# A change to a kernel

A Trainium2 kernel in raw Bass. Each change is traced through the code before it is run; then its result is given, and at the end why.

## The inputs

From the reference program:

~~~python
D_MODEL = 1024
BATCH = 1
SEQ = 1024
DEPTH = 1
HEAD_DIM = 64
BLK = 128
CONV_CH = D_MODEL // 4
CONV_K = 31
SWA_HEADS = 4
SWA_KV_HEADS = 2
SWA_WINDOW = 128
RET_HEADS = 4
RET_QK = 64
RET_V = 128
NSA_HEADS = 4
NSA_CMP_LEN = 32
NSA_CMP_STRIDE = 16
NSA_CMP_HIDDEN = 256
NSA_SLC_LEN = 64
NSA_TOPN = 8
NSA_WINDOW = 512
NSA_FORCE = 1e4
N_EXPERTS = 64
TOP_K = 6
N_GROUPS = 8
TOPK_GROUPS = 4
D_EXPERT = D_MODEL // 4
ROUTE_SCALE = 2.5
MOE_BLK = 128
N_BRANCH = 4
ALPHA = (2 * DEPTH) ** 0.25
BETA = (8 * DEPTH) ** -0.25
LN_EPS = 1e-5
NEG_INF = -1e30
IN_WIDTHS = (
    2 * CONV_CH,
    SWA_HEADS * HEAD_DIM, SWA_KV_HEADS * HEAD_DIM, SWA_KV_HEADS * HEAD_DIM,
    RET_HEADS * RET_QK, RET_HEADS * RET_QK, RET_HEADS * RET_V, RET_HEADS * RET_V,
    NSA_HEADS * HEAD_DIM,
    HEAD_DIM, HEAD_DIM, HEAD_DIM, HEAD_DIM, HEAD_DIM, HEAD_DIM,
    3 * NSA_HEADS,
    N_BRANCH * D_MODEL,
)
kernel_name = 'hybrid_conv_swa_retention_nsa_moe_deepnorm'
~~~

The reference program's inputs, by name, type and shape:

~~~text
x: float32 [1, 1024, 1024]
w_in: float32 [1, 1024, 7308]
conv_dw: float32 [1, 31, 256]
conv_db: float32 [1, 256]
conv_ln_g: float32 [1, 256]
conv_ln_b: float32 [1, 256]
swa_sink: float32 [1, 4]
ret_gn_g: float32 [1, 512]
ret_gn_b: float32 [1, 512]
nsa_pe_k: float32 [1, 32, 64]
nsa_w1_k: float32 [1, 2048, 256]
nsa_w2_k: float32 [1, 256, 64]
nsa_pe_v: float32 [1, 32, 64]
nsa_w1_v: float32 [1, 2048, 256]
nsa_w2_v: float32 [1, 256, 64]
p_conv: float32 [1, 256, 1024]
p_swa: float32 [1, 256, 1024]
p_ret: float32 [1, 512, 1024]
p_nsa: float32 [1, 256, 1024]
w_out: float32 [1, 1024, 1024]
ln1_g: float32 [1, 1024]
ln1_b: float32 [1, 1024]
router_w: float32 [1, 64, 1024]
router_b: float32 [1, 64]
moe_wg: float32 [1, 64, 1024, 256]
moe_wu: float32 [1, 64, 1024, 256]
moe_wd: float32 [1, 64, 256, 1024]
sh_wg: float32 [1, 1024, 256]
sh_wu: float32 [1, 1024, 256]
sh_wd: float32 [1, 256, 1024]
ln2_g: float32 [1, 1024]
ln2_b: float32 [1, 1024]
~~~

## The kernel

This version passes the check below. Parts that the changes do not touch are left out, as marked.

~~~python
from contextlib import ExitStack
import numpy as np
import concourse.bass as bass
from concourse import mybir
F32, F32R, I32 = mybir.dt.float32, mybir.dt.float32r, mybir.dt.int32
ALU, ACT, AX = mybir.AluOpType, mybir.ActivationFunctionType, mybir.AxisListType
P = 128
D = 1024
S = 1024
KD = D // P
NT = S // P
HALF = 512
CONV_K, CONV_C = 31, 2
DH = 64
NCMP, CMP_LEN, CMP_STRIDE, CMP_HID = 63, 32, 16, 256
NSLC, SLC = 16, 64
E, NG, TOPG, TOPK, FE = 64, 8, 4, 6, 256
EG = E // NG
ALPHA = float(2 ** 0.25)
EPS = 1e-5
ROUTE = 2.5
BIG = 1e33
NEG = -1e30
SLOPES = [2.0 ** -(i + 1) for i in range(8)]
# ... lines 25 to 30 stand in the diff
            'sh_wg', 'sh_wu', 'sh_wd', 'ln2_g', 'ln2_b']
O_CONV, O_SQ, O_SK, O_SV, O_RQ, O_RK, O_RV, O_RG, O_NQ = 0, 512, 768, 896, 1024, 1280, 1536, 2048, 2560
O_KC, O_KS, O_VS, O_KW, O_VW, O_GT, O_MG = 2816, 2944, 3008, 3072, 3136, 3200, 3212
def constants():
    q = np.arange(P)[:, None].astype(np.float64)
    out = {}
    out['ident'] = np.eye(P)
    j = np.arange(1024)[None, :]
    d = q + 896 - j
    out['dist_sel'] = np.where(d >= 0, d, BIG)
    j = np.arange(640)[None, :]
    d = q + 512 - j
    out['dist_win'] = np.where((d >= 0) & (d < 512), d, BIG)
    j = np.arange(256)[None, :]
    d = q + 128 - j
# ... lines 46 to 85 left out
def chunk_list():
# ... lines 87 to 94 left out
    gates = [('merge', (j, b), one(O_MG + b * D + j * P)) for j in range(KD) for b in range(4)]
# ... lines 96 to 107 left out
def attention_pairs():
# ... lines 109 to 111 left out
    for n in range(NT):
        for c in range(2):
            nsa.append(dict(kind='win', n=n, c=c, heads=(2 * c, 2 * c + 1), b0=max(0, n - 4), nb=min(n + 1, 5)))
            nsa.append(dict(kind='sel', n=n, c=c, heads=(2 * c, 2 * c + 1), b0=0, nb=n + 1))
# ... lines 116 to 124 left out
def schedule():
    items = []
    for q in range(5):
        items += [('xt', g) for g in range(4 * q, min(4 * q + 4, 16))]
        if q:
            items.append(('mm', q - 1))
    state = dict(q=4, fill=0, pv=0)
    last = 4 * NCH
    def adv(n):
        for _ in range(n):
            if state['q'] < last:
                items.append(('mm', state['q']))
# ... lines 137 to 139 left out
    def fill(kind, *a):
        items.append(('fill', state['fill'], kind, a))
        state['fill'] += 1
    upto(WHERE['ret_q', 0])
    items.append(('conv_h',))
    for k in range(CONV_K):
        items.append(('tap', k))
        adv(2 if k % 3 == 0 else 1)
    adv(2)
    for c in ('conv_mean', 'conv_var', 'conv_out'):
        items.append((c,))
        adv(4)
    def retention(p):
        items.append(('ret_a', p, 0))
        for n in range(NT):
            adv(1)
            if n + 1 < NT:
                items.append(('ret_a', p, n + 1))
            items.append(('ret_b', p, n))
        items.append(('ret_norm', p))
# ... lines 160 to 163 left out
        items.append(('ret_store', p))
# ... lines 165 to 173 left out
    def attention(pairs, rate):
        debt = 0.0
        waiting = []
        def product():
            pr, blocks = waiting.pop()
            items.append(('pv', state['pv'], pr['p'], blocks))
            pr['last_pv'] = state['pv']
            state['pv'] += 1
            if pr['c'] == 1 and pr['kind'] != 'win' and blocks[-1] == pr['nb'] - 1:
                items.append(('out', pr['kind'], pr['n']))
        def both(what, k):
            for e in range(2):
                items.append((what, 2 * pairs[k]['p'] + e))
        for k in range(-1, len(pairs) + 1):
            if k + 1 < len(pairs):
                pr = pairs[k + 1]
                if pr['kind'] == 'sel' and pr['c'] == 0:
                    items.append(('sel_table', pr['n']))
                items.append(('score', pr['p']))
# ... lines 193 to 199 left out
            if k >= 1:
# ... lines 201 to 204 left out
                for g, blocks in enumerate(groups):
# ... lines 206 to 213 left out
                    waiting.append((prev, blocks))
# ... lines 215 to 225 left out
    for l in range(0, CMP_LEN, HID_STEP):
        items.append(('hidden', l))
        adv(1)
    items.append(('hidden_t',))
    adv(1)
    items.append(('compress',))
    adv(1)
    for n in range(NT):
        items.append(('cmp_score', n))
# ... lines 235 to 247 left out
        self.eng, self.sem, self.n = eng, sem, 0
# ... lines 249 to 252 left out
def front(nc, d, c_ap, c_at, yt, gates, y_done, half_merged, wo_in, piece_in, sem, keep):
    with ExitStack() as ctx:
        work_at = (nc.sbuf_base + 31) // 32 * 32
        def sb(name, shape, dt=F32):
            return ctx.enter_context(nc.sbuf_tensor(name, shape, dt))
# ... lines 258 to 262 left out
        x_hi, x_lo = sb('x_hi', [P, KD, S], F32R), sb('x_lo', [P, KD, S], F32R)
# ... lines 264 to 266 left out
        reg_a_at = nc.sbuf_base
# ... lines 268 to 287 left out
        bank = [ctx.enter_context(nc.psum_tensor(f'a_bank{i}', [P, HALF], F32)) for i in range(8)]
# ... lines 289 to 296 left out
        x_nat = view(reg_a, 0, NT, D)
# ... lines 298 to 344 left out
        W = work_at
        work = [nc.alloc_sbuf_tensor_at(f'work{i}', [P, KD * S], F32, offset=W + 4 * KD * S * i)[:, :] for i in range(2)]
        merged, w_out = (w.rearrange('p (k s) -> p k s', k=KD) for w in work)
        at = lambda name, shape, kb, dt=F32R: nc.alloc_sbuf_tensor_at(name, shape, dt, offset=W + 2 * 4 * KD * S + 1024 * kb)
        y_hi = [at('y_hi0', [P, 10, HALF], 0), None]
        p_raw, p_hi, p_lo = [at('p_raw0', [P, 10, P], 20, F32)], [at('p_hi0', [P, 10, P], 25)], [at('p_lo0', [P, 10, P], 30)]
        p_raw.append(at('p_raw1', [P, 10, P], 35, F32))
        Z = lambda name, shape, kb, dt=F32R: nc.alloc_sbuf_tensor_at(name, shape, dt, offset=reg_a_at + 1024 * kb)
        y_lo = [Z(f'y_lo{h}', [P, 10, HALF], 20 * h) for h in range(2)]
        y_hi[1] = Z('y_hi1', [P, 10, HALF], 40)
        p_hi.append(Z('p_hi1', [P, 10, P], 60))
        p_lo.append(Z('p_lo1', [P, 10, P], 65))
# ... lines 357 to 387 left out
        def _(sp):
# ... lines 389 to 395 left out
            def load_first(part):
                ks = slice(4 * part, 4 * part + 4)
                for dst, src, width in CHUNKS[0][2]:
                    sp.dma_start(w_raw[:, 0, ks, dst:dst + width],
                                 d['w_in'][0, 512 * part:512 * part + 512, src:src + width].rearrange(
                                     '(k p) n -> p k n', p=P)).then_inc(w_in_s[0] if part else w_first_in, 16)
# ... lines 402 to 464 left out
        def _(pool):
# ... lines 466 to 478 left out
            def split(c):
# ... lines 480 to 486 left out
                pool.tensor_tensor(w_lo[:, c % 2, :, :], w_raw[:, c % 2, :, :], w_hi[:, c % 2, :, :].bitcast(F32),
                                   ALU.subtract).then_inc(w_lo_ready, 1)
            for item in SCHEDULE:
                if item[0] == 'mm' and item[1] % 4 == 3 and item[1] // 4 + 2 < NCH:
                    split(item[1] // 4 + 2)
# ... lines 492 to 524 left out
            for j in range(1, KD):
                pool.wait_ge(p_hi_ready, j)
                pool.tensor_tensor(p_lo[j % 2][:, :, :], p_raw[j % 2][:, :, :], p_hi[j % 2][:, :, :].bitcast(F32),
                                   ALU.subtract).then_inc(p_lo_ready, 1)
        @block.tensor
        def _(pe):
            def quarter(q):
                c, h, part = q // 4, q // 2 % 2, q % 2
# ... lines 533 to 540 left out
                if part == 0 and c >= 1:
                    pe.wait_ge(half_out, 2 * c + h - 1)
                for k in range(4 * part, 4 * part + 4):
                    cols = slice(h * HALF, (h + 1) * HALF)
                    for j, (w, x) in enumerate(((w_hi, x_hi), (w_hi, x_lo), (w_lo, x_hi))):
                        ins = pe.matmul(bank[h][:, :], w[:, c % 2, k, :], x[:, k, cols],
                                        start=(k == 0 and j == 0), stop=(k == KD - 1 and j == 2))
                if part == 1:
# ... lines 549 to 736 left out
            for j in range(KD):
# ... lines 738 to 740 left out
                for h in range(2):
                    if j:
                        pe.wait_ge(half_merged, 2 * j + h - 1)
                    for b, (lo, hi) in enumerate(SPLIT):
# ... lines 745 to 748 left out
                        for c in range(lo, hi):
                            for i, (w, y) in enumerate(((p_hi, y_hi), (p_hi, y_lo), (p_lo, y_hi))):
                                ins = pe.matmul(bank[4 * h + b][:, :], w[j % 2][:, c, :], y[h][:, c, :],
                                                start=c == lo and i == 0, stop=c == hi - 1 and i == 2)
                        ins.then_inc(y_done, 1)
        @block.scalar
        def _(act):
            order = Order(act, act_order)
            def half(c, h):
# ... lines 758 to 777 left out
                if kind == 'kskw':
                    cols = slice(h * HALF, (h + 1) * HALF)
                    act.activation(k_slc[0:64, cols], bank[h][0:64, :], ACT.Copy)
                    act.activation(k_win[64:128, cols], bank[h][64:128, :], ACT.Copy).then_inc(half_out, 1)
                    return
                f, kw = (ACT.Tanh, dict(scale=0.5)) if kind in ('conv_gate', 'gate') else (ACT.Copy, {})
                act.activation(home(c, h), bank[h][:, :], f, **kw).then_inc(half_out, 1)
            for item in SCHEDULE:
                what = item[0]
                if item == ('xt', 4):
                    act.wait_ge(w_first_in, 16 * len(CHUNKS[0][2]))
                    act.activation(w_hi[:, 0, 0:4, :], w_raw[:, 0, 0:4, :], ACT.Copy).then_inc(w_first_hi, 1)
                if item == ('xt', 8):
                    act.wait_ge(w_in_s[0], raw_total(0))
                    act.activation(w_hi[:, 0, 4:8, :], w_raw[:, 0, 4:8, :], ACT.Copy).then_inc(w_hi_ready, 1)
                if item == ('mm', 2):
                    act.wait_ge(w_in_s[1], raw_total(1))
                    act.activation(w_hi[:, 1, :, :], w_raw[:, 1, :, :], ACT.Copy).then_inc(w_hi_ready, 1)
# ... lines 796 to 800 left out
                elif what == 'xt':
# ... lines 802 to 804 left out
                    act.activation(x_hi[:, k, h * HALF:(h + 1) * HALF], bank[2 + g % 4][:, :], ACT.Copy
# ... lines 806 to 816 left out
                elif what == 'ret_a':
# ... lines 818 to 823 left out
                    act.activation(v_n[:, s, :, :], T[:, 0:2 * P], ACT.Copy)
                    act.activation(RET[pair]['g'][:, :, n * P:(n + 1) * P],
                                   T[:, 2 * P:4 * P].rearrange('p (e c) -> p e c', e=2), ACT.Copy).then_inc(ret_v_out, 1)
# ... lines 827 to 832 left out
                elif what == 'fill':
# ... lines 834 to 841 left out
                    elif kind == 'gate':
                        act.activation(gate_n[:, :, :], B[:, 0:96].rearrange('p (n g) -> p n g', n=NT), ACT.Copy, scale=0.5,
# ... lines 844 to 856 left out
                    act.activation(out, src, ACT.Copy).then_inc(fill_out, 1)
                elif what == 'out':
# ... lines 859 to 864 left out
                    act.activation(out_t[:, n % 2], bank[7][:, 256 * (n % 2):256 * (n % 2) + 256], ACT.Copy
# ... lines 866 to 883 left out
                elif what == 'hidden_t':
                    act.wait_ge(hid_t_done, 1)
                    act.activation(hid[:, :, 0:NCMP],
                                   bank[2][:, 0:256].rearrange('p (j c) -> p j c', j=4)[:, :, 0:NCMP], ACT.Copy
                                   ).then_inc(hid_out, 1)
                elif what == 'compress':
                    act.wait_ge(cmp_done, 1)
                    act.activation(k_cmp[:, 0:NCMP], bank[3][:, 0:NCMP], ACT.Copy)
                    act.activation(v_cmp[0:NCMP, :], bank[4][0:NCMP, 0:DH], ACT.Copy).then_inc(cmp_out, 1)
# ... lines 893 to 898 left out
            def p_high(j):
# ... lines 900 to 902 left out
                act.activation(p_hi[j % 2][:, :, :], p_raw[j % 2][:, :, :], ACT.Copy).then_inc(p_hi_ready, 1)
            for i, (a, b, cols) in enumerate(PIECES):
# ... lines 905 to 909 left out
                act.activation(y_hi[i // 4][:, a:b, :], y_raw(a, b, cols), ACT.Copy).then_inc(y_hi_ready, 1)
# ... lines 911 to 913 left out
        def _(dve):
# ... lines 915 to 918 left out
            for item in SCHEDULE:
                what = item[0]
                if item == ('xt', 4):
                    dve.wait_ge(w_first_hi, 1)
                    dve.tensor_tensor(w_lo[:, 0, 0:4, :], w_raw[:, 0, 0:4, :], w_hi[:, 0, 0:4, :].bitcast(F32),
                                      ALU.subtract).then_inc(w_first_lo, 1)
                if item == ('xt', 8):
                    dve.wait_ge(w_hi_ready, 1)
                    dve.tensor_tensor(w_lo[:, 0, 4:8, :], w_raw[:, 0, 4:8, :], w_hi[:, 0, 4:8, :].bitcast(F32),
                                      ALU.subtract).then_inc(w_lo_ready, 1)
                if item == ('mm', 2):
                    dve.wait_ge(w_hi_ready, 2)
                    dve.tensor_tensor(w_lo[:, 1, :, :], w_raw[:, 1, :, :], w_hi[:, 1, :, :].bitcast(F32),
                                      ALU.subtract).then_inc(w_lo_ready, 1)
                if what == 'xt':
# ... lines 934 to 937 left out
                    dve.tensor_tensor(x_lo[:, k, cols], bank[2 + g % 4][:, :], x_hi[:, k, cols].bitcast(F32),
                                      ALU.subtract).then_inc(x_lo_ready, 1)
# ... lines 940 to 959 left out
                elif what == 'conv_mean':
                    dve.wait_ge(conv_mean_done, 1)
                    for h in range(2):
                        cols = slice(h * HALF, (h + 1) * HALF)
                        order.after(dve.tensor_tensor(conv_y[:, :, cols], conv_y[:, :, cols],
                                                      bcast(bank[2 + h][:, :], 1, 2), ALU.subtract))
# ... lines 966 to 1011 left out
                elif what == 'ret_norm':
# ... lines 1013 to 1023 left out
                    for e in range(2):
                        for n in range(NT):
                            j, blk = e * NT + n, R['v'][:, e, n * P:(n + 1) * P]
                            ins = dve.tensor_scalar(blk, blk, o_mv[:, j, 0:1], o_rstd[:, j:j + 1], ALU.subtract,
# ... lines 1028 to 1086 left out
                elif what == 'fill' and item[2] == 'pe':
                    dve.wait_ge(fill_out, item[1] + 1)
                    src = kcvc.rearrange('p (i l) -> p l i', l=CMP_STRIDE)
                    for part in range(2):
                        rows = slice(CMP_STRIDE * part, CMP_STRIDE * (part + 1))
                        dve.tensor_tensor(z_cmp[:, rows, 0:NCMP], src[:, :, part:part + NCMP],
                                          bcast(pe_t[:, rows], 2, NCMP), ALU.add).then_inc(z_ready, 1)
                elif what == 'cmp_score':
# ... lines 1095 to 1107 left out
                    dve.tensor_tensor(t, t, bcast(c_max[:, :], 2, NCMP), ALU.subtract).then_inc(cmax_done, 1)
# ... lines 1109 to 1129 left out
            dve.tensor_tensor(p_lo[0][:, :, :], p_raw[0][:, :, :], p_hi[0][:, :, :].bitcast(F32), ALU.subtract
                              ).then_inc(p_lo_first, 1)
            for i, (a, b, cols) in enumerate(PIECES):
# ... lines 1133 to 1140 left out
                dve.tensor_tensor(y_lo[i // 4][:, a:b, :], y_raw(a, b, cols), y_hi[i // 4][:, a:b, :].bitcast(F32), ALU.subtract
# ... lines 1142 to 1161 left out
def back(nc, d, c_at, merged, w_out, work, rings_at, half_merged, wo_in, piece_in, consts_moe, x1d, acc, acc_odd, slots, x1, out, sem):
    with ExitStack() as ctx:
        def sb(name, shape, dt=F32):
            return ctx.enter_context(nc.sbuf_tensor(name, shape, dt))
        x1_n = x1[:, 0:NT * D].rearrange('p (n d) -> p n d', d=D)
        x1_t = x1[:, NT * D + NU * D:2 * NT * D].rearrange('p (t k c) -> p t k c', t=NU, c=P)
        spare = x1[:, 2 * NT * D:2 * NT * D + 2048]
        scores = sb('scores', [P, NT, E])
        cst, rb = sb('e_const', [P, consts_moe.shape[1]]), sb('rb', [P, E])
        sh_at = (nc.sbuf_base + 31) // 32 * 32
        sh = sb('sh', [P, 6144])
        assert nc.sbuf_base == sh_at + 4 * 6144
        late_at = (nc.sbuf_base + 31) // 32 * 32
        x1_late = sb('x1_late', [P, NT - NU, KD, P])
        assert nc.sbuf_base == late_at + 4 * (NT - NU) * D
        turned_x1 = lambda t: x1_t[:, t, :, :] if t < NU else x1_late[:, t - NU, :, :]
        bank = [ctx.enter_context(nc.psum_tensor(f'e_bank{i}', [P, HALF], F32)) for i in range(8)]
# ... lines 1179 to 1185 left out
        norm1 = sb('norm1', [P, 2 * D])
        g1, b1 = norm1[:, 0:D], norm1[:, D:2 * D]
        hidden, silu, u_sb = (norm1[:, 512 * i:512 * (i + 1)].rearrange('p (s f) -> p s f', s=2) for i in range(3))
        hid_t = [a.rearrange('p (j c) -> p j c', j=2) for a in (norm1[:, 1536:1792], work[:, 2048:2304])]
        n_blk, end_blk, le, ek = (norm1[:, 1792 + 64 * i:1792 + 64 * (i + 1)] for i in range(4))
        r_nat, r_t = x1_n[0:E, NT - 1, :], sb('r_t', [P, KD, E])
        eps = sb('b_eps', [P, 1])
        stats, mv, sd = sb('ln_stats', [P, 2, 2, 6]), sb('ln_mv', [P, 2, 2]), sb('ln_sd', [P, 2])
        w_gu = nc.alloc_sbuf_tensor_at('w_gu', [P, 4, 2, KD, FE], F32, offset=rings_at)
        w_d = nc.alloc_sbuf_tensor_at('w_d', [P, 4, 2, D], F32, offset=rings_at + 4 * 2 * KD * S)
        w4 = lambda i: work[:, 2048 * i:2048 * (i + 1)].rearrange('p (s c) -> p s c', s=2)
        x_g, y_out, s_row = w4(0), w4(2), w4(3)
        s_acc = y_out
        tail_gu = w_gu[:, 0, :, :, :].rearrange('p m k f -> p (m k f)').rearrange('p (k f) -> p k f', k=KD)
        tail_d = w_gu[:, 1, 0, :, :].rearrange('p k f -> p (k f)').rearrange('p (k n) -> p k n', k=2)
        d_hi, d_lo, h_hi, h_lo = (nc.alloc_sbuf_tensor_at(name, [P, 2, n], F32R, offset=sh_at + at) for name, n, at in (
# ... lines 1202 to 1208 stand in the diff
            (sh_at + 20 * D, spare_at))]
        x_gt = work[:, 2048:4096].rearrange('p (s k c) -> p s k c', s=2, c=P)
        wo_hi = nc.alloc_sbuf_tensor_at('wo_hi', [P, 4, D], F32R, offset=rings_at + 4 * 2 * KD * S)
        wo_lo = nc.alloc_sbuf_tensor_at('wo_lo', [P, 4, D], F32R, offset=rings_at + 4 * 4 * D)
# ... lines 1213 to 1219 stand in the diff
        small = lambda at, width: spare[:, 1536 + at:1536 + at + width]
        biased, t8, cand, cut, key = small(0, E), small(64, E), small(128, E + 2), small(194, E + 2), small(260, E)
        gs, cut_g, top_g, top, g_sum = small(324, 12), small(336, 12), small(348, 8), small(356, 8), small(364, 1)
        key_top, gate6 = small(366, 8), small(374, TOPK)
        steps = work[:, 0:512].rearrange('p (e s) -> p e s', s=8)
        entry, place = sb('entry', [P, NT, TOPK, 2], I32), sb('place', [P, NT, TOPK], I32)
        table, ends = sb('table', [1, 2 * MAXB + 1], I32), sb('ends', [1, E], I32)
        words = sb('words', [1, MAXB - 2], I32)
        table_f = work[0:1, 3072:3072 + 2 * MAXB]
        row_gate = sb('row_gate', [P, 2])
        idx, idx_out = sb('idx', [P, 2], I32), sb('idx_out', [P, 2], I32)
        rows2 = x1[:, NT * D:2 * NT * D].rearrange('p (n d) -> p n d', d=D)
        tail_t = u_sb.rearrange('p s (j c) -> p s j c', j=2)
        scale, shift = sb('ln2_scale', [P, NT]), sb('ln2_shift', [P, NT])
        e_in, s_gu_done = sem('early_in'), sem('s_gu_done')
        x_in = acc_row_in = piece_in
        ln_in, id_in = sem('ln_in'), sem('id_in')
        r_tr, r_ready, c_order, eps_set = sem('r_tr'), sem('r_ready'), sem('c_order'), sem('b_eps_set')
        mix_done, xa_ready, mv_done, sd_done, pre_read, x1_done = (sem('mix_done'), sem('xa_ready'), sem('mv_done'),
                                                                   sem('sd_done'), sem('pre_read'), sem('x1_done'))
        x1_tr, x1_t_out, router_done, x1_stored = sem('x1_tr'), sem('x1_t_out'), sem('router_done'), sem('x1_stored')
        scored, tail_in = sem('scored'), sem('tail_in')
        wo_hi_ready, wo_lo_ready, m_hi_ready, m_lo_ready = (
            sem(n) for n in ('wo_hi_ready', 'wo_lo_ready', 'm_hi_ready', 'm_lo_ready'))
        d_hi_ready, d_lo_ready, h_hi_ready = sem('d_hi_ready'), sem('d_lo_ready'), sem('h_hi_ready')
# ... lines 1245 to 1252 stand in the diff
        s_silu, s_h, s_ht, s_ht_out, s_down, s_y, s_acc_ready = (
            sem(n) for n in ('s_silu', 's_h', 's_ht', 's_ht_out', 's_down', 's_y', 's_acc_ready'))
        acc_in = [sem('acc_in0'), sem('acc_in1')]
        x_scaled, acc_rest, last_done = sem('x_scaled'), sem('acc_rest'), sem('last_done')
        w_gu_in, w_d_in = ([sem(f'{n}{i}') for i in range(4)] for n in ('w_gu_in', 'w_d_in'))
        gathered = [sem('gathered0'), sem('gathered1')]
        gu_landed, d_landed, gu_blocks, d_blocks = sem('gu_landed'), sem('d_landed'), sem('gu_blocks'), sem('d_blocks')
        idx_ready, gate_ready, xt_done, xgt_ready, sg_ready, h_ready, ht_done, ht_ready, \
            y_act, gathers, so_ready = (
                sem(n) for n in ('idx_ready', 'gate_ready', 'xt_done', 'xgt_ready', 'sg_ready',
                                 'h_ready', 'ht_done', 'ht_ready', 'y_act', 'gathers', 'so_ready'))
        scale_done, normed, gained = sem('scale_done'), sem('normed'), sem('gained')
        ln_in2, mv_done2, sd_done2, row_done, out_stored = (
            sem(n) for n in ('ln_in2', 'mv_done2', 'sd_done2', 'row_done', 'out_stored'))
        block = ctx.enter_context(nc.Block())
        CREDIT = ((gu_blocks, 2), (d_blocks, 2), (h_ready, 2), (ht_done, 2), (y_act, 1), (xt_done, 1),
                  (ht_ready, 1), (so_ready, 1))
        def trips(eng):
            eng.wait_ge(tab_ready, 1)
            return eng.value_load(table[0:1, 2 * MAXB:2 * MAXB + 1], min_val=1, max_val=MAXB // 2 - 4)
        def expert_of(eng, b):
            return eng.value_load(table[0:1, bass.ds(b, 1)], min_val=0, max_val=E - 1)
# ... lines 1275 to 1281 stand in the diff
        def _(sp):
            def load_up(e, s):
                for m, name in enumerate(('moe_wg', 'moe_wu')):
                    sp.dma_start(w_gu[:, s, m, :, :].rearrange('p k f -> p (k f)'),
                                 d[name][0, bass.ds(e, 1)].rearrange('a (p k) f -> p (a k f)', k=KD)
                                 ).then_inc(w_gu_in[s], 16)
            def load_down(e, s):
                sp.dma_start(w_d[:, s, :, :].rearrange('p k f -> p (k f)'),
                             d['moe_wd'][0, bass.ds(e, 1)].rearrange('a (p k) f -> p (a k f)', k=2)
                             ).then_inc(w_d_in[s], 16)
            def up_landed(s, turn):
                sp.wait_ge(w_gu_in[s], 32 * turn + 32)
                sp.sem_inc(gu_landed, 1)
            def down_landed(s, turn):
                sp.wait_ge(w_d_in[s], 16 * turn + 16)
                sp.sem_inc(d_landed, 1)
            def blocks_until(e):
                return sp.value_load(ends[0:1, bass.ds(e, 1)], min_val=0, max_val=MAXB)
            def step(k, s, turn):
                if not isinstance(k, int) or k + 3 < E:
                    sp.wait_ge(gu_blocks, blocks_until(k - 1) + 2)
                    load_up(k + 3, (s + 3) % 4)
                if not isinstance(k, int) or k + 1 < E:
                    up_landed((s + 1) % 4, turn + (s + 1) // 4)
                if not isinstance(k, int) or 2 <= k < E - 2:
# ... lines 1307 to 1312 left out
            sp.dma_start(g1, d['ln1_g'].broadcast_to([P, D])).then_inc(ln_in, 16)
            sp.dma_start(b1, d['ln1_b'].broadcast_to([P, D])).then_inc(ln_in, 16)
# ... lines 1315 to 1320 left out
            for i, name in enumerate(('sh_wg', 'sh_wu')):
                sp.dma_start(s_gu[:, :, i * FE:(i + 1) * FE], d[name][0].rearrange('(k p) f -> p k f', p=P)
# ... lines 1323 to 1355 left out
            for k in range(E - 4, E):
                step(k, k % 4, k // 4)
                if k == E - 3:
                    sp.wait_ge(gu_blocks, blocks_until(E - 4) + 2)
                    for i, name in enumerate(('sh_wg', 'sh_wu')):
                        sp.dma_start(tail_gu[:, :, i * FE:(i + 1) * FE], d[name][0].rearrange('(k p) f -> p k f', p=P)
                                     ).then_inc(tail_in, 16)
                if k == E - 2:
                    sp.wait_ge(gu_blocks, blocks_until(E - 3) + 2)
                    sp.dma_start(tail_d, d['sh_wd'][0].rearrange('(k p) n -> p k n', p=P)).then_inc(tail_in, 16)
                    sp.dma_start(g2, d['ln2_g'].broadcast_to([P, D])).then_inc(ln_in2, 16)
                    sp.dma_start(b2, d['ln2_b'].broadcast_to([P, D])).then_inc(ln_in2, 16)
            sp.wait_ge(d_blocks, 2 * n + 4)
            sp.wait_ge(scattered[0], 16 * n + 32)
# ... lines 1370 to 1380 left out
        def _(pool):
            def gather(s, blk):
                pool.wait_ge(idx_ready, blk + 1)
                if not isinstance(blk, int) or blk >= 2:
                    pool.wait_ge(xt_done, blk)
                pool.sem_inc(gathers, 1)
                pool.indirect_dma_start(out=x_g[:, s, :], out_offset=None, in_=x1d[:, :],
                                        in_offset=bass.IndirectOffsetOnAxis(ap=idx[:, s:s + 1], axis=0),
# ... lines 1389 to 1395 left out
            def merged_low(t):
                pool.wait_ge(m_hi_ready, t + 1)
                cols = slice(t * P, (t + 1) * P)
                pool.tensor_tensor(m_lo[:, :, cols], merged[:, 4:8, cols], m_hi[:, t % 2, :, :].bitcast(F32), ALU.subtract
# ... lines 1400 to 1405 left out
            pool.dma_start(slots.rearrange('(p c) w -> p (c w)', p=P),
                           slots_sb[:, 0:NT * E, :].rearrange('p c w -> p (c w)')).then_inc(zero_in, 16)
# ... lines 1408 to 1410 left out
            pool.dma_start(x1d[S:S + P, :], zero).then_inc(zero_in, 16)
            pool.dma_start(acc[S:S + P, :], zero).then_inc(scattered[0], 16)
            pool.dma_start(acc_odd[S:S + P, :], zero).then_inc(scattered[1], 16)
            for t in range(NT):
                pool.dma_start(acc_odd[t * P:(t + 1) * P, :], zero).then_inc(zero_in, 16)
            def place_rows(n):
                pool.wait_ge(placed, n + 1)
                for i in range(TOPK):
                    pool.indirect_dma_start(out=slots[:, :],
                                            out_offset=bass.IndirectOffsetOnAxis(ap=place[:, n, i:i + 1], axis=0),
# ... lines 1421 to 1424 left out
            pool.wait_ge(zero_in, 16 * NT + 32)
# ... lines 1426 to 1453 left out
            def body(b, s, i, ahead=True):
# ... lines 1455 to 1458 left out
                pool.wait_ge(scattered[s], 16 * i + 16)
                pool.sem_inc(gathers, 1)
                pool.indirect_dma_start(out=(acc, acc_odd)[s][:, :], out_offset=bass.IndirectOffsetOnAxis(ap=idx_out[:, s:s + 1], axis=0),
                                        in_=y_out[:, s, :], in_offset=None, bounds_check=S - 1, oob_is_err=False,
                                        compute_op=ALU.add
                                        ).then_inc(scattered[s], 16)
# ... lines 1465 to 1471 left out
            pool.wait_ge(scattered[0], 16 * n + 32)
            pool.wait_ge(scattered[1], 16 * n + 32)
# ... lines 1474 to 1482 left out
        def _(pe):
# ... lines 1484 to 1504 left out
            def shared_up(t, part=None):
                s = t % 2
                if t >= 2 and part != 1:
                    pe.wait_ge(s_silu, t - 1)
                for k in range(KD) if part is None else range(4 * part, 4 * part + 4):
                    ins = pe.matmul(bank[s][:, :], turned_x1(t)[:, k, :], (s_gu if t < NU else tail_gu)[:, k, :], start=k == 0,
                                    stop=k == KD - 1)
                if part != 0:
# ... lines 1513 to 1524 left out
                for h in range(2):
                    for j in range(2):
                        ins = pe.matmul(bank[2 + h][:, :], hid_t[t % 2][:, j, :], s_d[:, j, h * HALF:(h + 1) * HALF],
                                        start=j == 0, stop=j == 1)
                ins.then_inc(s_down, 1)
            def turn(blk, s, count):
                pe.wait_ge(gathered[s], count)
                if not isinstance(blk, int) or blk >= 1:
                    pe.wait_ge(xgt_ready, blk)
                for k in range(KD):
                    ins = pe.transpose(bank[4 + k // 4][:, (k % 4) * P:(k % 4 + 1) * P],
                                       x_g[:, s, :].rearrange('p (c k) -> p k c', k=KD)[:, k, :], ident)
                ins.then_inc(xt_done, 1)
            def up(blk, s, e, part):
                if part == 0:
# ... lines 1540 to 1556 stand in the diff
                                        start=k == 0, stop=k == KD - 1)
                if part == 1:
                    ins.then_inc(gu_blocks, 1)
            def down(b, s):
                pe.wait_ge(d_lo_ready, 2 * b + 2)
                pe.wait_ge(ht_ready, b + 2)
                pe.wait_ge(y_act, b + 1)
                for h in range(2):
                    cols = slice(h * HALF, (h + 1) * HALF)
                    for j in range(2):
                        for i, (x, w) in enumerate(((h_hi, d_hi), (h_hi, d_lo), (h_lo, d_hi))):
                            ins = pe.matmul(bank[2 + h][:, :], x[:, j, :], w[:, j, cols], start=j == 0 and i == 0,
                                            stop=j == 1 and i == 2)
                ins.then_inc(d_blocks, 1)
            def counts(n):
# ... lines 1572 to 1662 left out
            for part in range(2):
                up(0, 0, e_first, part)
# ... lines 1665 to 1684 left out
            pe.wait_ge(words_ready, 1)
# ... lines 1686 to 1691 left out
            tail_turn(4)
            pe.wait_ge(y_act, 2 * n + 3)
            tail_down(4)
            shared_up(6)
            tail_turn(5)
            tail_down(5)
            shared_up(7)
            tail_turn(6)
            tail_down(6)
            tail_turn(7)
            tail_down(7)
        @block.scalar
        def _(act):
            def turned(blk, s):
# ... lines 1706 to 1716 stand in the diff
                act.activation(silu[:, s, :], bank[s][:, 0:FE], ACT.Silu).then_inc(sg_ready, 1)
            def x1_turned(t):
                act.wait_ge(x1_tr, t + 1)
                for h in range(2):
                    ins = act.activation(turned_x1(t)[:, 4 * h:4 * h + 4, :],
                                         bank[4 + h][:, :].rearrange('p (k c) -> p k c', k=4), ACT.Copy)
                ins.then_inc(x1_t_out, 1)
            def scored_rows(t):
                act.wait_ge(router_done, t + 1)
                act.activation(scores[:, t, :], bank[6][:, t * E:(t + 1) * E], ACT.Sigmoid).then_inc(scored, 1)
            def shared_gated(t):
                s = t % 2
                act.wait_ge(s_gu_done, t + 1)
                if t >= 2:
                    act.wait_ge(s_h, t - 1)
                act.activation(silu[:, s, :], bank[s][:, 0:FE], ACT.Silu)
                act.activation(u_sb[:, s, :], bank[s][:, FE:2 * FE], ACT.Copy).then_inc(s_silu, 1)
            def merged_high(t):
                if t >= 2:
                    act.wait_ge(mix_done, t - 1)
                act.activation(m_hi[:, t % 2, :, :], merged[:, 4:8, t * P:(t + 1) * P], ACT.Copy).then_inc(m_hi_ready, 1)
# ... lines 1738 to 1740 left out
            for k in range(4):
                act.activation(wo_hi[:, k, :], w_out[:, 4 + k, :], ACT.Copy).then_inc(wo_hi_ready, 1)
            merged_high(1)
            act.wait_ge(r_tr, 1)
            act.activation(r_t[:, :, :], bank[7][:, :].rearrange('p (k e) -> p k e', e=E), ACT.Copy).then_inc(r_ready, 1)
            act.wait_ge(eps_set, 1)
            for t in range(NT):
                act.wait_ge(x_in[t], 32)
                act.activation(x1_n[:, t, :], x1_n[:, t, :], ACT.Copy, scale=ALPHA).then_inc(xa_ready, 1)
# ... lines 1750 to 1764 left out
            for t in range(NU):
# ... lines 1766 to 1769 left out
                act.activation(hid_t[t % 2], bank[4][:, 0:2 * P].rearrange('p (j c) -> p j c', j=2), ACT.Copy
                               ).then_inc(s_ht_out, 1)
                if t + 1 < NU:
                    shared_gated(t + 1)
                act.activation(x1_n[:, NU + t, :], x1_n[:, NU + t, :], ACT.Copy, scale=ALPHA).then_inc(x_scaled, 1)
                if t >= 2:
                    act.wait_ge(acc_in[s], 16 * (t // 2))
                act.activation(s_row[:, s, :], x1_n[:, t, :], ACT.Copy, scale=ALPHA)
                act.wait_ge(s_down, t + 1)
                for h in range(2):
                    ins = act.activation(s_acc[:, s, h * HALF:(h + 1) * HALF], bank[2 + h][:, :], ACT.Copy)
                ins.then_inc(s_y, 1)
            turned(0, 0)
            n = trips(act)
# ... lines 1784 to 1790 stand in the diff
                act.wait_ge(s_gu_done, t + 1)
                act.activation(silu[:, t % 2, :], bank[t % 2][:, 0:FE], ACT.Silu).then_inc(s_silu, 1)
            def tail_turned(t):
                act.wait_ge(s_ht, t + 1)
                act.activation(tail_t[:, t % 2, :, :], bank[6 + t % 2][:, 0:2 * P].rearrange(
                    'p (j c) -> p j c', j=2), ACT.Copy).then_inc(s_ht_out, 1)
            def down_high(b, e):
                act.wait_ge(d_landed, e + 1)
                act.wait_ge(d_blocks, b + 2)
                for j in range(2):
                    act.activation(d_hi[:, j, :], w_d[:, bass.ds(e & 3, 1), j, :].rearrange('p a f -> p (a f)'), ACT.Copy
                                   ).then_inc(d_hi_ready, 1)
            def body(b, s, i, ahead1=True, ahead=True):
                w = word_of(act, b)
                down_high(b, w & 63)
                act.wait_ge(ht_done, b + 3)
                act.activation(h_hi, bank[6][:, 0:2 * P].rearrange('p (j c) -> p j c', j=2), ACT.Copy
                               ).then_inc(h_hi_ready, 1)
                if ahead1:
                    gated(b + 1, 1 - s)
                else:
                    tail_gated(NU)
                if ahead:
# ... lines 1814 to 1820 stand in the diff
                act.activation(y_out[:, s, HALF:D], bank[3][:, :], ACT.Copy).then_inc(y_act, 1)
            act.wait_ge(words_ready, 1)
            turned(1, 1)
            with act.Fori(0, n) as i:
                for s in range(2):
                    body(2 * i + s, s, i)
            body(2 * n, 0, n, ahead=False)
            body(2 * n + 1, 1, n, ahead1=False, ahead=False)
            def deviation(t):
                act.wait_ge(mv_done2, t + 1)
                act.activation(sd[:, t % 2:t % 2 + 1], mv[:, t % 2, 1:2], ACT.Sqrt, bias=eps[:, 0:1]).then_inc(sd_done2, 1)
            def normal(t):
                act.wait_ge(scale_done, t + 1)
                act.activation(rows2[:, t, :], rows2[:, t, :], ACT.Identity, scale=scale[:, t:t + 1],
# ... lines 1835 to 1858 left out
        def _(dve):
# ... lines 1860 to 1864 left out
            def normed1(t):
# ... lines 1866 to 1879 left out
                X(dve.tensor_scalar(row, row, mv[:, s, 0:1], sd[:, s:s + 1], ALU.subtract, ALU.mult))
# ... lines 1881 to 1920 left out
            for k in range(4):
                dve.wait_ge(wo_hi_ready, k + 1)
                dve.tensor_tensor(wo_lo[:, k, :], w_out[:, 4 + k, :], wo_hi[:, k, :].bitcast(F32), ALU.subtract
# ... lines 1924 to 1952 left out
            X(dve.tensor_tensor(ek[:, 1:2], const('row'), ek[:, 1:2], ALU.subtract))
# ... lines 1954 to 1960 left out
            def slot_word(column, slot):
                return slots_sb[:, bass.ds(slot.with_bounds(min_val=0, max_val=(NT + 1) * E - 1), 1), column:column + 1].rearrange(
                    'p a w -> p (a w)')
            def take_idx(blk, s, slot):
                if not isinstance(blk, int) or blk >= 2:
                    dve.wait_ge(xt_done, blk)
                dve.tensor_copy(idx[:, s:s + 1], slot_word(0, slot)).then_inc(idx_ready, 1)
            def take_gate(blk, s, slot):
                if not isinstance(blk, int) or blk >= 2:
                    dve.wait_ge(h_ready, blk + 1)
                dve.tensor_copy(row_gate[:, s:s + 1], slot_word(1, slot).bitcast(F32)).then_inc(gate_ready, 1)
            def hide(blk, s):
                dve.wait_ge(sg_ready, blk + 1)
                dve.wait_ge(ht_done, blk + 1)
# ... lines 1975 to 1989 stand in the diff
                for j in range(2):
                    dve.wait_ge(d_hi_ready, 2 * b + j + 1)
                    dve.tensor_tensor(d_lo[:, j, :], w_d[:, bass.ds(slot, 1), j, :].rearrange('p a f -> p (a f)'),
                                      d_hi[:, j, :].bitcast(F32), ALU.subtract).then_inc(d_lo_ready, 1)
                dve.wait_ge(h_hi_ready, b + 1)
                dve.tensor_tensor(h_lo, bank[6][:, 0:2 * P].rearrange('p (j c) -> p j c', j=2), h_hi.bitcast(F32),
                                  ALU.subtract).then_inc(ht_ready, 1)
            def body(b, s, i, ahead1=True, ahead=True):
                w = word_of(dve, b)
                if ahead:
                    v = word_of(dve, b + 1) >> 10
                    u = word_of(dve, b + 2) >> 10
                down_low(b, w & 3)
                if ahead1:
                    hide(b + 1, 1 - s)
# ... lines 2005 to 2012 stand in the diff
            L = MAXB - 2
            dve.scalar_tensor_tensor(words[:, :], table_f[:, MAXB + 2:2 * MAXB], 1024.0, table_f[:, MAXB:MAXB + L], ALU.mult,
                                     ALU.add).then_inc(words_ready, 1)
            dve.wait_ge(words_ready, 1)
            w = word_of(dve, 0)
            v = word_of(dve, 1)
            dve.wait_ge(slots_in, 16)
            for k, slot in enumerate((w & 1023, v & 1023)):
# ... lines 2021 to 2027 stand in the diff
            row_low(1, 1)
            with dve.Fori(0, n) as i:
                for s in range(2):
                    body(2 * i + s, s, i)
            def tail_hidden(t):
                dve.wait_ge(s_silu, t + 1)
                dve.tensor_tensor(hidden[:, t % 2, :], bank[t % 2][:, FE:2 * FE], silu[:, t % 2, :], ALU.mult
                                  ).then_inc(s_h, 1)
            body(2 * n, 0, n, ahead=False)
            body(2 * n + 1, 1, n, ahead1=False, ahead=False)
            dve.wait_ge(ht_done, 2 * n + 3)
            tail_hidden(4)
            dve.wait_ge(ht_done, 2 * n + 4)
            tail_hidden(5)
            dve.wait_ge(s_ht, NU + 1)
            tail_hidden(6)
            dve.wait_ge(ln_in2, 32)
            def scales(t):
# ... lines 2046 to 2081 left out
def program(nc, d, consts, c_at, consts_moe, e_at, out):
    yt = nc.dram_tensor('yt', (10, P, S), F32, kind='Internal').ap()
    gates = nc.dram_tensor('gates', (KD, 4, P, S), F32, kind='Internal').ap()
    x1d = nc.dram_tensor('x1d', (S + P, D), F32, kind='Internal').ap()
    acc, acc_odd = (nc.dram_tensor(k, (S + P, D), F32, kind='Internal').ap() for k in ('acc', 'acc_odd'))
    slots = nc.dram_tensor('slots', (S * E, 2), I32, kind='Internal').ap()
    with ExitStack() as ctx:
        def sem(name):
            return ctx.enter_context(nc.semaphore(name))
        d = dict(d, ident=consts_moe[:, e_at['ident'][0]:e_at['ident'][0] + P])
        used = []
        def sem_mixers(name):
            used.append(nc.alloc_semaphore(name=name))
# ... lines 2095 to 2097 left out
        for i in range(2):
            rings_at = (nc.sbuf_base + 31) // 32 * 32
            ctx.enter_context(nc.sbuf_tensor(f'held{i}', [P, KD * S], F32))
        merged, w_out = (w.rearrange('p (k s) -> p k s', k=KD) for w in work)
        assert nc.sbuf_base == rings_at + 4 * KD * S
# ... lines 2103 to 2106 left out
def kernel(**inputs):
# ... lines 2108 to 2114 left out
    out = nc.dram_tensor('out_0', (1, S, D), F32, kind='ExternalOutput').ap()
# ... lines 2116 to 2118 left out
~~~

## The check

Each version is built for the chip and then run in the instruction-level simulator with its race detector on. The run must end, and the outputs must be finite and agree with the reference within bounds. A version can fail by a data race, a semaphore race, a deadlock, NaN or inf, wrong values, a read of memory that it has not written, or a refusal by the build. The simulator fills memory that was never written with NaN and refuses most reads of bytes that still belong to an earlier tile.

## Change 1, to the kernel above

~~~diff
--- before.py
+++ after.py
@@ -25,6 +25,8 @@
 SLOPE_SWA, SLOPE_NSA = SLOPES[:4], SLOPES[4:]
 MAXB = 128
 NU = NT // 2
+PARTS = 3
+PLAIN = KD - 2 * PARTS
 IN_NAMES = ['x', 'w_in', 'conv_dw', 'conv_db', 'conv_ln_g', 'conv_ln_b', 'swa_sink', 'ret_gn_g', 'ret_gn_b',
             'nsa_pe_k', 'nsa_w1_k', 'nsa_w2_k', 'nsa_pe_v', 'nsa_w1_v', 'nsa_w2_v', 'p_conv', 'p_swa', 'p_ret',
             'p_nsa', 'w_out', 'ln1_g', 'ln1_b', 'router_w', 'router_b', 'moe_wg', 'moe_wu', 'moe_wd',
@@ -1202,7 +1204,7 @@
             ('d_hi', D, 0), ('d_lo', D, 8 * D), ('h_hi', P, 16 * D), ('h_lo', P, 16 * D + 8 * P)))
         d_hi, d_lo, h_hi, h_lo = d_hi[:, :, :], d_lo[:, :, :], h_hi[:, :, :], h_lo[:, :, :]
         work_at, spare_at = rings_at - 4 * KD * S, rings_at + 4 * (KD * S + 2 * NT * D)
-        u_hi = nc.alloc_sbuf_tensor_at('u_hi', [P, 2, 2, 2, FE], F32R, offset=work_at + 4 * 6 * D)
+        u_hi = [nc.alloc_sbuf_tensor_at(f'u_hi{j}', [P, 2, 2, FE], F32R, offset=work_at + 4 * (6 + j) * D) for j in range(2)]
         x_hi = nc.alloc_sbuf_tensor_at('x_g_hi', [P, 2, KD, P], F32R, offset=work_at + 4 * 2 * D)
         x_lo = nc.alloc_sbuf_tensor_at('x_g_lo', [P, 4, P], F32R, offset=sh_at + 16 * D + 16 * P)
         u_lo = [nc.alloc_sbuf_tensor_at(f'u_lo{j}', [P, 2, 2, FE], F32R, offset=at) for j, at in enumerate(
@@ -1213,7 +1215,12 @@
         m_hi = nc.alloc_sbuf_tensor_at('m_hi', [P, 2, 4, P], F32R, offset=late_at + 4 * (NT - NU - 1) * D)
         m_lo = nc.alloc_sbuf_tensor_at('m_lo', [P, 4, S], F32R, offset=work_at + 4 * 4 * S)
         g2, b2 = (w_gu[:, 1, 1, 4 * i:4 * i + 4, :].rearrange('p k f -> p (k f)') for i in range(2))
+        zero_at = (nc.sbuf_base + 31) // 32 * 32
         zero = sb('zero', [P, D])[:, :]
+        assert nc.sbuf_base == zero_at + 4 * D
+        u_lo.append(nc.alloc_sbuf_tensor_at('u_lo2', [P, 2, 2, FE], F32R, offset=zero_at))
+        u_hi.append(sb('u_hi2', [P, 2, 2, FE], F32R))
+        x_lo4 = sb('x_g_lo4', [P, 4 - PLAIN, P], F32R)
         slots_sb = sb('slots_sb', [P, (NT + 1) * E, 2], I32)
         mask, run = (spare[:, 512 * i:512 * (i + 1)].rearrange('p (n e) -> p n e', n=NT) for i in range(2))
         picked = spare[:, 1024:1024 + TOPK * E].rearrange('p (i e) -> p i e', i=TOPK)
@@ -1245,8 +1252,7 @@
         zero_set, zero_in = sem('zero_set'), sem('zero_in')
         scattered = [sem('scattered0'), sem('scattered1')]
         odd_in = [sem(f'odd_in{t}') for t in range(NT)]
-        words_ready, u_hi_ready, u_lo_pool, u_lo_dve = (sem('words_ready'), sem('u_hi_ready'), sem('u_lo_pool'),
-                                                        sem('u_lo_dve'))
+        words_ready, u_hi_ready, u_lo_dve = sem('words_ready'), sem('u_hi_ready'), sem('u_lo_dve')
         d_order, mask_done, counted, ek_done, tab_done, tab_ready, placed, slots_put, slots_in, slots_set, key_read = (
             sem('d_order'), sem('mask_done'), sem('counted'), sem('ek_done'), sem('tab_done'), sem('tab_ready'),
             sem('placed'), sem('slots_put'), sem('slots_in'), sem('slots_set'), sem('key_read'))
@@ -1275,7 +1281,7 @@
         def word_of(eng, c):
             return eng.value_load(words[0:1, bass.ds(c, 1)], min_val=0, max_val=2 ** 20 - 1)
         def up_weights(slot, j):
-            return w_gu[:, bass.ds(slot, 1), :, 4 + 2 * j:6 + 2 * j, :].rearrange('p a m k f -> p (a m) (k f)')
+            return w_gu[:, bass.ds(slot, 1), :, PLAIN + 2 * j:PLAIN + 2 * j + 2, :].rearrange('p a m k f -> p (a m) (k f)')
         def up_part(u):
             return u.rearrange('p m k f -> p m (k f)')
         @block.sync
@@ -1540,17 +1546,17 @@
                     pe.wait_ge(gu_landed, e + 1)
                     pe.wait_ge(xgt_ready, blk + 1)
                     pe.wait_ge(h_ready, blk + 1)
-                split = part == 1 and not (isinstance(blk, int) and blk == 0)
-                if split:
-                    pe.wait_ge(u_lo_dve, 3 * blk)
+                split = not (isinstance(blk, int) and blk == 0)
                 out = bank[s][:, :].rearrange('p (m f) -> p m f', m=2)
                 for k in range(4 * part, 4 * part + 4):
-                    if split:
-                        j, i = divmod(k - 4, 2)
-                        hi, lo = x_hi[:, s, k, :], x_lo[:, k - 4, :]
-                        pe.matmul(out, hi, u_hi[:, j, :, i, :], start=False, stop=False)
+                    if split and k >= PLAIN:
+                        j, i = divmod(k - PLAIN, 2)
+                        if i == 0:
+                            pe.wait_ge(u_lo_dve, (PARTS + 1) * (blk - 1) + j + 2)
+                        hi, lo = x_hi[:, s, k, :], (x_lo[:, k - 4, :] if k >= 4 else x_lo4[:, k - PLAIN, :])
+                        pe.matmul(out, hi, u_hi[j][:, :, i, :], start=False, stop=False)
                         pe.matmul(out, hi, u_lo[j][:, :, i, :], start=False, stop=False)
-                        ins = pe.matmul(out, lo, u_hi[:, j, :, i, :], start=False, stop=k == KD - 1)
+                        ins = pe.matmul(out, lo, u_hi[j][:, :, i, :], start=False, stop=k == KD - 1)
                     else:
                         ins = pe.matmul(out, x_gt[:, s, k, :],
                                         w_gu[:, bass.ds(e & 3, 1), :, k, :].rearrange('p a m f -> p (a m) f'),
@@ -1706,11 +1712,12 @@
                 act.wait_ge(xt_done, blk + 2)
                 act.wait_ge(gu_blocks, blk + 1)
                 high = x_gt if isinstance(blk, int) and blk == 0 else x_hi
-                act.activation(x_gt[:, s, 0:4, :], bank[4][:, :].rearrange('p (k c) -> p k c', k=4), ACT.Copy)
+                act.activation(x_gt[:, s, 0:PLAIN, :], bank[4][:, 0:PLAIN * P].rearrange('p (k c) -> p k c', c=P), ACT.Copy)
+                act.activation(high[:, s, PLAIN:4, :], bank[4][:, PLAIN * P:].rearrange('p (k c) -> p k c', c=P), ACT.Copy)
                 act.activation(high[:, s, 4:8, :], bank[5][:, :].rearrange('p (k c) -> p k c', k=4), ACT.Copy
                                ).then_inc(xgt_ready, 1)
             def up_high(slot, j):
-                act.activation(up_part(u_hi[:, j, :, :, :]), up_weights(slot, j), ACT.Copy).then_inc(u_hi_ready, 1)
+                act.activation(up_part(u_hi[j]), up_weights(slot, j), ACT.Copy).then_inc(u_hi_ready, 1)
             def gated(blk, s):
                 act.wait_ge(gu_blocks, blk + 3)
                 act.wait_ge(h_ready, blk + 1)
@@ -1784,7 +1791,7 @@
             e_one = expert_of(act, 1)
             act.wait_ge(s_acc_ready, NU)
             act.wait_ge(gu_landed, e_one + 1)
-            for j in range(2):
+            for j in range(PARTS):
                 up_high(e_one & 3, j)
             gated(0, 0)
             def tail_gated(t):
@@ -1814,7 +1821,8 @@
                     act.wait_ge(gu_landed, ((w >> 10) & 63) + 1)
                     up_high((w >> 10) & 3, 0)
                     turned(b + 2, s)
-                    up_high((w >> 10) & 3, 1)
+                    for j in range(1, PARTS):
+                        up_high((w >> 10) & 3, j)
                 act.wait_ge(d_blocks, b + 3)
                 act.wait_ge(scattered[s], 16 * i + 16)
                 act.activation(y_out[:, s, 0:HALF], bank[2][:, :], ACT.Copy)
@@ -1975,15 +1983,14 @@
                 dve.wait_ge(gate_ready, blk + 1)
                 dve.scalar_tensor_tensor(hidden[:, s, :], bank[s][:, FE:2 * FE], row_gate[:, s:s + 1], silu[:, s, :],
                                          ALU.mult, ALU.mult).then_inc(h_ready, 1)
-            def up_low(blk, slot):
-                dve.wait_ge(u_hi_ready, 2 * blk - 1)
-                dve.tensor_tensor(up_part(u_lo[0]), up_weights(slot, 0), up_part(u_hi[:, 0, :, :, :]).bitcast(F32),
-                                  ALU.subtract).then_inc(u_lo_dve, 1)
-                dve.wait_ge(u_hi_ready, 2 * blk)
-                dve.tensor_tensor(up_part(u_lo[1]), up_weights(slot, 1), up_part(u_hi[:, 1, :, :, :]).bitcast(F32),
+            def up_low(blk, slot, j):
+                dve.wait_ge(u_hi_ready, PARTS * (blk - 1) + j + 1)
+                dve.tensor_tensor(up_part(u_lo[j]), up_weights(slot, j), up_part(u_hi[j]).bitcast(F32),
                                   ALU.subtract).then_inc(u_lo_dve, 1)
             def row_low(blk, s):
                 dve.wait_ge(xgt_ready, blk + 1)
+                dve.tensor_tensor(x_lo4[:, :, :], bank[4][:, PLAIN * P:].rearrange('p (k c) -> p k c', c=P),
+                                  x_hi[:, s, PLAIN:4, :].bitcast(F32), ALU.subtract)
                 dve.tensor_tensor(x_lo[:, :, :], bank[5][:, :].rearrange('p (k c) -> p k c', k=4),
                                   x_hi[:, s, 4:8, :].bitcast(F32), ALU.subtract).then_inc(u_lo_dve, 1)
             def down_low(b, slot):
@@ -2005,8 +2012,10 @@
                 if ahead:
                     take_gate(b + 3, 1 - s, v)
                     take_idx(b + 4, s, u)
+                    up_low(b + 2, (w >> 10) & 3, 0)
                     row_low(b + 2, s)
-                    up_low(b + 2, (w >> 10) & 3)
+                    for j in range(1, PARTS):
+                        up_low(b + 2, (w >> 10) & 3, j)
                 dve.wait_ge(scattered[s], 16 * i + 16)
                 dve.tensor_copy(idx_out[:, s:s + 1], slot_word(0, w & 1023)).then_inc(so_ready, 1)
             X(dve.tensor_copy(table_f, bank[5][0:1, 0:2 * MAXB]))
@@ -2021,7 +2030,11 @@
                 take_idx(k, k, slot)
                 take_gate(k, k, slot)
             take_idx(2, 0, w >> 10)
-            up_low(1, v & 3)
+            dve.wait_ge(zero_in, 16 * NT + 32)
+            for k in range(2):
+                dve.wait_ge(scattered[k], 16)
+            for j in range(PARTS):
+                up_low(1, v & 3, j)
             hide(0, 0)
             take_gate(2, 0, w >> 10)
             take_idx(3, 1, v >> 10)
~~~

### Trace

1. The hunks in order.
- Constants: `PARTS = 3`, `PLAIN = KD - 2*PARTS` = 2.
- `u_hi` becomes a list, entries 0 and 1 at `work_at + 4*(6+j)*D`.
- `u_lo[2]` is laid over `zero`. `u_hi2` (4096 B) and `x_lo4` (1024 B) are new.
- Semaphores `u_lo_pool` and the old form go; `u_hi_ready` and `u_lo_dve` stay.
- `up_weights` starts at k = 2 + 2j.
- PE `up`: the split covers k = 2..7, with waits on `u_lo_dve` of `(PARTS+1)*(blk-1)+j+2`.
- ACT `turned` writes bank 4 out in two pieces; `up_high` runs for three j, in the prologue and in the body.
- DVE: `up_low` takes j, `row_low` gains `x_lo4`, the body order becomes up 0, row, up 1, up 2, and the prologue waits for `zero` to be free.

2. Addresses. Each `u_hi[j]` holds 2*2*256 = 1024 floats, 4096 B. Entries 0 and 1 fill work floats 6144..8191, the bytes of the old five-dimensional `u_hi`. `x_hi` starts at work float 2048 with KD*P per s, the same layout as `x_gt`, so k = 2, 3 of `x_hi` and k = 0, 1 of `x_gt` lie side by side without overlap.

3. Space. Growth is 5120 B plus rounding. The widths of `e_const` and some buffers are not printed, so the total cannot be formed. `u_lo2` needs 4*D bytes and `zero` has exactly 4*D, held by the assertion.

4. Does `u_lo2` overwrite `zero` while a DMA still reads it? `zero_in` receives 16 from slots, 16 from x1d and 8*16 from `acc_odd`: 160 = `16 * NT + 32`. The two remaining readers add 16 to `scattered[0]` and `scattered[1]`. DVE waits for 160, 16 and 16 before `up_low(1, ..., 0)`. The first scatter needs the first body's output, so it cannot supply those 16. Full counts mean landed data, so the reuse closes on these lines. Any other use of `zero` is in unprinted lines.

5. Operands. DVE's `x_lo4` subtraction has one PSUM input (bank 4) and one SBUF input, 256 columns each. `bank[4][:, PLAIN*P:]` is 256 wide, giving k = 2, c = 128; `x_hi[:, s, 2:4, :]` matches. For block 0, `high` is `x_gt` and PE takes the plain branch for every k. For later blocks k = 0 opens with start and k = 7 stops. All shapes agree.

6. ACT counts. `u_hi_ready` rises 3 per block. `up_low` waits `3*(blk-1)+j+1`: block 1 gives 1, 2, 3; block 2 gives 4, 5, 6. ACT issues j = 0, `turned`, j = 1, j = 2 in the body; DVE consumes j = 0, then row on `xgt_ready`, then 1, 2. No cycle.

7. `u_lo_dve` counts for a middle block, blk = b+2. Before it the count is 4*(blk-1). DVE adds: up 0 → +1, row → +2, up 1 → +3, up 2 → +4. PE waits +2 before k = 2, +3 before k = 4, +4 before k = 6. For blk 2 these are 6, 7, 8: k = 2 has `u_lo[0]`, `x_lo4` and `x_lo`. Correct; the last block follows the same body.

8. Does the prologue use the same order for blk 1? The printed order is `for j in range(PARTS): up_low(1, v & 3, j)`, `hide(0, 0)`, `take_gate(2, ...)`, `take_idx(3, ...)`, then `row_low(1, 1)`. Counts: up 0 → 1, up 1 → 2, up 2 → 3, row → 4. PE for blk 1 waits 0+0+2 = 2 before k = 2, 3 before k = 4, 4 before k = 6. At k = 2 PE reads `x_lo4[:, 0, :]` as `lo`, and the count 2 only proves `up_low` j = 0 and 1. At k = 4 PE reads `x_lo[:, 0, :]`, and 3 proves only the three `up_low`. The row's increment, the fourth, is first required at k = 6. The removed wait was `3 * blk` = 3, all three old increments, and the order did not matter then.

9. Do other waits of `up(1, ...)` cover it? `gu_landed` is SP's. `xgt_ready >= 2` comes from ACT's `turned(1, 1)`, the very event that releases `row_low(1, 1)`, so it starts both sides. `h_ready >= 2` is met by the credit of 2 in `CREDIT`; even `hide(0, 0)` precedes `row_low` on DVE. None orders PE's read after the DVE write.

10. Could PE's program order cover it? The PE body is in left-out lines. `down(0)` needs `d_lo_ready >= 2`, which DVE issues after `row_low(1, 1)`, so an `up(1)` placed after `down(0)` would be ordered. In the ACT body, `gated(b+1)` (needing `up(b+1)`) stands before the wait `d_blocks >= b+3` for `down(b)`, and DVE does `hide(b+1)` in the same place. That fits `up(b+1)` ahead of `down(b)`, but the unseen lines hold the final word. The transposes of hidden block 0 need only `hide(0, 0)`, which precedes `row_low`.

11. Which symptom comes first? After `xgt_ready` reaches 2, DVE needs a 256-column subtract for `x_lo4`, while PE first runs plain fp32 matmuls at k = 0, 1 and two split products. The write probably lands before the read in time, so never-written bytes are probably not read. The pair is still unordered, which a race detector reports. If DVE lags in `hide` or `take_idx`, PE would read unwritten `x_lo4` instead.

12. Reuse in the other direction. `row_low(b+2)` waits `xgt_ready >= b+3`; ACT reaches `turned(b+2)` only after `gated(b+1)` waited `gu_blocks >= b+4`, so `up(b+1)` has finished with `x_lo`, `x_lo4`, `u_hi` and `u_lo`. SP reloads a `w_gu` slot on `gu_blocks`, and `up` required all four increments by k = 6, so ACT's and DVE's slot reads are done. `turn` on banks 4 and 5 is likewise after them if it follows `up(blk-1, 1)`; that placement is unprinted.

13. Weighing. Addresses, counts of later blocks and the `zero` reuse hold. The fault is block 1: its prologue order puts the row last, but PE's thresholds assume it second. Expected first report: a data race on `x_lo4` between DVE's subtract and PE's k = 2 matmul, with an unwritten read as the runner-up.

Verdict before the run: it fails with a data race (chance of passing: 10 in 100).

### Result

The version failed with a data race.

~~~text
RaceCondition: Single-core race (core 0)
READ(x_g_lo4) without proper synchronization with prior op WRITE(x_g_lo4) which is DVE instruction #1572, but this READ is only synchronized with DVE instructions through #1569.
Prior Instruction I-13026 : DVE TensorTensor wait:S[xgt_ready]>=2 out=[dt.float32r@x_g_lo4_set:[[256, 128], [1, 256]]] in=[dt.float32@e_bank4_set+256:[[512, 128], [1, 256]], dt.float32@x_g_hi_9813_set+1280:[[2048, 128], [1, 256]]] op=AluOpType.subtract 
Current Instruction I-11397 :  PE Matmult out=[dt.float32@e_bank1_set:[[512, 128], [1, 512]]] in=[dt.float32r@u_hi0_9811_set:[[1024, 128], [512, 2], [1, 256]], dt.float32r@x_g_lo4_set:[[256, 128], [1, 128]]] start_tensor_calc=False stop_tensor_calc=False tile_size=(128, 128) tile_position=(0, 0) 
~~~

## Trying a fix

Step 8 found it. The message's write waits for `xgt_ready` >= 2, so it is `row_low(1, 1)`; the read with `u_hi0` into `e_bank1` is block 1's k = 2. The count of 2 there must include the row, as in the body: the prologue order needs mending.

~~~diff
--- before.py
+++ after.py
@@ -2034,10 +2034,11 @@
             for k in range(2):
                 dve.wait_ge(scattered[k], 16)
-            for j in range(PARTS):
-                up_low(1, v & 3, j)
+            up_low(1, v & 3, 0)
             hide(0, 0)
             take_gate(2, 0, w >> 10)
             take_idx(3, 1, v >> 10)
             row_low(1, 1)
+            for j in range(1, PARTS):
+                up_low(1, v & 3, j)
             with dve.Fori(0, n) as i:
                 for s in range(2):
~~~

Block 1 now counts up 0, row, up 1, up 2 as 1 to 4, so waits of 2, 3 and 4 cover each operand. `row_low` still follows `hide(0, 0)`, and the moved subtractions have their `u_hi_ready` counts early, so no printed cycle arises. The total stays 4, and `u_lo2` stays behind the `zero` waits. A fault hidden so far, such as an unprinted PE order or reader of `zero`, is the main risk. Chance of passing: 85 in 100.

The patched version passed the check.

The run confirms the order of block 1: 2, 3 and 4 now cover each operand PE reads. The patch cures the fault; the patched version was not run on a chip. It gives up the chance for `up_low` 1 and 2 of block 1 to run before `hide(0, 0)`. Raising PE's wait for block 1 to 4 at k = 2 should also do, with a special case; this was not run.

## Why change 1 failed

The rule is that a count on a semaphore that one engine raises proves, of that engine's increments, only those issued up to it, so a threshold covers an operand that this engine writes only where the issue order puts its write within that count; this comes from the code. Before the change, PE waited once for `3 * blk`, every increment, so the prologue's order did not matter. A chip could be harmed (not run): the Trainium skill's architecture page calls unsynchronised concurrent access to the same memory a real hazard.

The trace in hindsight. The forecast before the first run was right. Steps 8 and 9 decided it, and both hold: the first on what each count proves, the second on the other waits in `up`.

Step 10 rested on left-out PE lines. The result settles that no earlier PE wait covers the row; that the order reaches PE through `hide(0, 0)` is likely and fits the remark on the transposes. Step 11's timing was a guess. Its case of a lag in `hide` is then likely false, because PE would wait for `hide(0, 0)` too; a lag after it, as in `take_idx`, remains possible. Steps 3, 4 and 12 also leaned on unprinted lines; the patched version's pass shows no failure there.

To carry over. When one semaphore counts several producers' increments and a change splits a single wait for all of them into staged thresholds, list the increments in issue order for the prologue as well as the loop body, and check what each threshold proves.
